# A change to a kernel

A Trainium2 kernel in raw Bass. Each change is traced through the code before it is run; then its result is given, and at the end why.

## The inputs

From the reference program:

~~~python
D_MODEL = 1024
BATCH = 1
SEQ = 512
DEPTH = 2
N_A_LAYERS = DEPTH // 2
N_B_LAYERS = DEPTH - N_A_LAYERS
EPS = 1e-5
N_MOD = 9
D_FF = 2816
FFN_HALF = 0.5
SSM_EXPAND = 2
D_INNER = SSM_EXPAND * D_MODEL
SSM_HEADDIM = 64
SSM_HEADS = D_INNER // SSM_HEADDIM
SSM_GROUPS = 8
SSM_STATE = 128
CONV_WIDTH = 4
CHUNK = 128
CONV_DIM = D_INNER + 2 * SSM_GROUPS * SSM_STATE
IN_PROJ_DIM = D_INNER + CONV_DIM + SSM_HEADS
ATT_HEADS = 16
KV_HEADS = 4
HEAD_DIM = 64
WINDOW = 128
kernel_name = "yoco_mamba2_swa_sink_macaron_adaln"
_drawn_inputs = setup_inputs
def setup_inputs(seed: int = 0) -> dict:
    key = jax.random.key(seed)
    ks = jax.random.split(key, 32)
    f32 = jnp.float32
    nrm = lambda k, shape, s: jax.random.normal(k, shape, f32) * s
    D = D_MODEL
    dt0 = jnp.exp(jax.random.uniform(ks[10], (N_A_LAYERS, SSM_HEADS), f32,
                                     np.log(1e-3), np.log(1e-1)))
    dt_bias = dt0 + jnp.log(-jnp.expm1(-dt0))
    return {
        "x": nrm(ks[0], (BATCH, SEQ, D), 1.0),
        "c": nrm(ks[1], (BATCH, D), 1.0),
        "ffn_norm_w": 1.0 + nrm(ks[2], (DEPTH, 2, D), 0.02),
        "ffn_w_gu": nrm(ks[3], (DEPTH, 2, D, 2 * D_FF), D ** -0.5),
        "ffn_w_down": nrm(ks[4], (DEPTH, 2, D_FF, D), D_FF ** -0.5),
        "mod_w": nrm(ks[5], (DEPTH, D, N_MOD * D), 0.5 * D ** -0.5),
        "mod_b": nrm(ks[6], (DEPTH, N_MOD * D), 0.02),
        "mix_norm_w": 1.0 + nrm(ks[7], (DEPTH, D), 0.02),
        "ssm_w_in": nrm(ks[8], (N_A_LAYERS, D, IN_PROJ_DIM), D ** -0.5),
        "ssm_conv_w": nrm(ks[9], (N_A_LAYERS, CONV_WIDTH, CONV_DIM), CONV_WIDTH ** -0.5),
        "ssm_conv_b": nrm(ks[11], (N_A_LAYERS, CONV_DIM), 0.02),
        "ssm_dt_bias": dt_bias,
        "ssm_a_log": jnp.log(jax.random.uniform(ks[12], (N_A_LAYERS, SSM_HEADS), f32, 1.0, 16.0)),
        "ssm_d": 1.0 + nrm(ks[13], (N_A_LAYERS, SSM_HEADS), 0.1),
        "ssm_norm_w": 1.0 + nrm(ks[14], (N_A_LAYERS, D_INNER), 0.02),
        "ssm_w_out": nrm(ks[15], (N_A_LAYERS, D_INNER, D), D_INNER ** -0.5),
        "kv_norm_w": 1.0 + nrm(ks[16], (D,), 0.02),
        "kv_mod_w": nrm(ks[17], (D, 2 * D), 0.5 * D ** -0.5),
        "kv_mod_b": nrm(ks[18], (2 * D,), 0.02),
        "w_kv": nrm(ks[19], (D, 2 * KV_HEADS * HEAD_DIM), D ** -0.5),
        "b_kv": nrm(ks[20], (2 * KV_HEADS * HEAD_DIM,), 0.02),
        "attn_w_q": nrm(ks[21], (N_B_LAYERS, D, ATT_HEADS * HEAD_DIM), D ** -0.5),
        "attn_b_q": nrm(ks[22], (N_B_LAYERS, ATT_HEADS * HEAD_DIM), 0.02),
        "attn_sinks": nrm(ks[23], (N_B_LAYERS, ATT_HEADS), 0.5),
        "attn_w_o": nrm(ks[24], (N_B_LAYERS, ATT_HEADS * HEAD_DIM, D), (ATT_HEADS * HEAD_DIM) ** -0.5),
        "attn_b_o": nrm(ks[25], (N_B_LAYERS, D), 0.02),
        "final_norm_w": 1.0 + nrm(ks[26], (D,), 0.02),
    }
def setup_inputs(seed=0):
    import zlib
    import numpy as np
    out = dict(_drawn_inputs(seed))
    spreads = {}
    factors = {'ffn_norm_w': 8.0,
     'mix_norm_w': 6.58,
     'ssm_conv_b': 21.217,
     'ssm_d': 200.0,
     'ssm_norm_w': 26.613,
     'kv_norm_w': 21.356,
     'kv_mod_b': 8.0,
     'b_kv': 64.0,
     'attn_b_q': 8.0,
     'attn_sinks': 200.0,
     'attn_b_o': 64.0,
     'final_norm_w': 23.397}
    for name, (base, spread) in spreads.items():
        noise = np.random.default_rng([zlib.crc32(name.encode()), seed]).standard_normal(out[name].shape)
        drawn = base * np.exp(spread * noise) if base else spread * noise
        out[name] = __import__('jax').numpy.asarray(drawn.astype(out[name].dtype))
    for name, factor in factors.items():
        out[name] = (out[name] * factor).astype(out[name].dtype)
    return out
~~~

## The kernel

This version passes the check below. Parts that the changes do not touch are left out, as marked.

~~~python
from contextlib import ExitStack
import concourse.bass as bass
from concourse import mybir
F32 = mybir.dt.float32
F32R = mybir.dt.float32r
ALU = mybir.AluOpType
ACT = mybir.ActivationFunctionType
AX = mybir.AxisListType
P = 128
D = 1024
T = 512
DT = D // P
# ... lines 13 to 15 left out
HEADS, GROUPS, HPG, HDIM = 32, 8, 4, 64
# ... lines 17 to 20 left out
RING = 4
ONE = 1
SLAB = 8 * P
# ... lines 24 to 41 left out
(M_SH1A, M_SC1A, M_G1A, M_SHMA, M_SCMA, M_GMA, M_SH2A, M_SC2A, M_G2A, M_KVSH, M_KVSC,
 M_SH1B, M_SC1B, M_G1B, M_SHMB, M_SCMB, M_GMB, M_SH2B, M_SC2B, M_G2B) = range(20)
NMOD = 20
# ... lines 45 to 54 left out
    _at += _n
NCOLS = _at
SSM_CONV = GROUPS * 4 * 5
NSSM = SSM_CONV + 16 + 16
# ... lines 59 to 65 stand in the diff
            return ctx.enter_context(nc.semaphore(name))
        def sb(stack, name, shape, dt=F32):
            return stack.enter_context(nc.sbuf_tensor(name, shape, dt))
        ones = sb(ctx, "ones", [P, P])
        eps = sb(ctx, "eps", [P, 1])
        spare = sb(ctx, "spare", [P, 17])
        cols = sb(ctx, "cols", [P, NCOLS])
        mod = sb(ctx, "mod", [P, NMOD, DT])
# ... lines 74 to 80 left out
        raw = sb(ctx, "raw", [P, RING, SLAB])
# ... lines 82 to 86 left out
        c_row = sb(ctx, "c_row", [P, D])
        def col(name):
            return cols[:, COLS[name][0]:COLS[name][1]]
        with ExitStack() as s:
            mod_raw = sb(s, "mod_raw", [P, 2, D])
            a_hi = sb(s, "a_hi", [P, FT, T], F32R)
            a_lo = sb(s, "a_lo", [P, FT, T], F32R)
        with ExitStack() as s:
# ... lines 95 to 100 stand in the diff
            xs = sb(s, "xs", [P, 2, 2, T])
            bc = sb(s, "bc", [P, 2, 2, T])
            zs = sb(s, "zs", [P, 2, T])
            with ExitStack() as r:
                sb(r, "gap1", [P, 3 * D])
# ... lines 106 to 111 left out
                after = sb(r, "after", [P, P])
# ... lines 113 to 128 left out
        with ExitStack() as s:
            k_all = sb(s, "k_all", [P, 2, T])
            v_all = sb(s, "v_all", [P, NCH, KV * HDIM])
            with ExitStack() as r:
                sb(r, "gap", [P, 2 * D])
# ... lines 134 to 146 left out
        bank = [ctx.enter_context(nc.psum_tensor(f"bank{i}", [P, T], F32)) for i in range(8)]
        raw_loaded = [sem(f"raw_loaded{i}") for i in range(RING)]
        w_hi, w_lo, slab_used = sem("w_hi"), sem("w_lo"), sem("slab_used")
        in_loaded, c_loaded, x_loaded = sem("in_loaded"), sem("c_loaded"), sem("x_loaded")
        ssm_loaded, att_loaded = sem("ssm_loaded"), sem("att_loaded")
        consts, c_ready = sem("consts"), sem("c_ready")
# ... lines 153 to 160 stand in the diff
        ss_step, sq_ready, x_ready, stat_done, rs_step = (
            sem("ss_step"), sem("sq_ready"), sem("x_ready"), sem("stat_done"), sem("rs_step"))
        t_ready, h_hi_ready, h_lo_ready = sem("t_ready"), sem("h_hi_ready"), sem("h_lo_ready")
        silu_done, a_ready, a_hi_ready, a_lo_ready = (
            sem("silu_done"), sem("a_ready"), sem("a_hi_ready"), sem("a_lo_ready"))
        out_ready, out_stored = sem("out_ready"), sem("out_stored")
        block = ctx.enter_context(nc.Block())
        def load_slab(sp, n, slot):
            sp.wait_ge(w_lo, n - RING + 1)
            sp.dma_start(raw[:, slot, :], w_stream[n]).then_inc(raw_loaded[slot], 16)
        def prep_hi(act, b4, l, width=SLAB):
            s = l % RING
            act.wait_ge(raw_loaded[s], 16 * (b4 + l // RING) + 16)
            act.wait_ge(slab_used, 4 * b4 + l + 1)
            nc.scalar.activation(w_hi_sb[:, s, 0:width], raw[:, s, 0:width], ACT.Copy).then_inc(w_hi, 1)
        def prep_lo(dve, b4, l, width=SLAB):
            s = l % RING
            dve.wait_ge(w_hi, 4 * b4 + l + 1)
            nc.vector.tensor_tensor(w_lo_sb[:, s, 0:width], raw[:, s, 0:width], w_hi_sb[:, s, 0:width],
                                    ALU.subtract).then_inc(w_lo, 1)
# ... lines 181 to 184 left out
        def use_slab(pe, b4, l, ps, m_hi, m_lo, k0=0, tiles=8, ktiles=8, ready=None):
            s = l % RING
            pe.wait_ge(w_lo, 4 * b4 + l + 1)
            for k in range(tiles):
# ... lines 189 to 191 left out
                mm = product3(ps, w_hi_sb[:, s, w], w_lo_sb[:, s, w], m_hi[:, k0 + k, :], m_lo[:, k0 + k, :],
                              k0 + k == 0, k0 + k == ktiles - 1)
            mm.then_inc(slab_used, 1)
# ... lines 195 to 200 left out
        def use_pair_half(pe, b4, l, banks, m_hi, m_lo, hf, ready=None, stat=None):
            for k in range(8):
# ... lines 203 to 207 left out
                for q in range(2):
# ... lines 209 to 211 left out
                    mm = product3(banks[q][:, half[hf]], w_hi_sb[:, s, w], w_lo_sb[:, s, w],
                                  m_hi[:, k, half[hf]], m_lo[:, k, half[hf]], k == 0, k == 7)
                    if k == 7 and hf == 1:
                        mm.then_inc(slab_used, 1)
        def use_pair(pe, b4, l, banks, m_hi, m_lo, ready=None):
            for k in range(8):
# ... lines 218 to 220 left out
                for q in range(2):
# ... lines 222 to 224 left out
                    mm = product3(banks[q][:, :], w_hi_sb[:, s, w], w_lo_sb[:, s, w], m_hi[:, k, :], m_lo[:, k, :],
                                  k == 0, k == 7)
                    if k == 7:
                        mm.then_inc(slab_used, 1)
        def mod_block(dve, v, j, first=False):
            if first:
                dve.wait_ge(first_loaded[8 * v + j], 16)
# ... lines 232 to 236 left out
            nc.vector.scalar_tensor_tensor(w, w, 1.0, c_row[:, :], ALU.mult, ALU.mult, accum_out=to).then_inc(mod_step, 1)
        def mod_collect(dve, v):
            dve.wait_ge(mod_step, 8 * v + 8)
            b = cols[:, COLS["modb"][0]:COLS["modb"][1]].rearrange("p (v j) -> p v j", j=DT)
            nc.vector.tensor_tensor(mod[:, v, :], mod[:, v, :], b[:, v, :], ALU.add).then_inc(mod_col, 1)
        def load_mod(sp, m, slot, first=False):
            if not first:
                sp.wait_ge(mod_step, m - 1)
            sp.dma_start(mod_raw[:, slot, :], w_mod[m]).then_inc(mod_loaded[slot], 16)
# ... lines 246 to 254 left out
        def add_square(dve, st, j):
            dve.wait_ge(sq_ready, ONE + x_before(st) + j)
            dve.wait_ge(ss_step, 9 * (st - 1) + j + 1)
            nc.vector.tensor_tensor(sumsq[:, :], sumsq[:, :], tmp[:, 0, :], ALU.add).then_inc(ss_step, 1)
        def stat_tensor(pe, st, hf):
            pe.wait_ge(ss_step, 9 * st)
            if hf == 1:
                pe.wait_ge(rs_step, rs_before(st) + 1)
# ... lines 263 to 266 left out
        def rstd_scalar(act, st, hf=None):
            at = slice(0, T) if hf is None else half[hf]
            done = 2 * (hf or 0) + rs_before(st)
            act.wait_ge(stat_done, done // 2 + 1)
            nc.scalar.activation(rstd[:, at], bank[6][:, at], ACT.Ln, bias=eps[:, 0:1], scale=1.0 / D).then_inc(rs_step, 1)
            act.wait_ge(rs_step, done + 1)
            nc.scalar.activation(rstd[:, at], rstd[:, at], ACT.Exp, scale=-0.5).then_inc(rs_step, 1)
        def columns_vector(dve, count, sc, w):
            nc.vector.scalar_tensor_tensor(scale_col[:, :], mod[:, sc, :], 1.0, w, ALU.add, ALU.mult).then_inc(col_step, 1)
# ... lines 276 to 280 left out
        def norm_vector(dve, st, hs, sh, hi, lo, hf=None, between=None):
# ... lines 282 to 284 left out
            def rest(j):
                dve.wait_ge(h_hi_ready, h0 + j + 1)
                nc.vector.scalar_tensor_tensor(lo[:, j, at], norm_tile(j, hf), mod[:, sh, j:j + 1], hi[:, j, at],
                                               ALU.add, ALU.subtract).then_inc(h_lo_ready, 1)
            dve.wait_ge(rs_step, rs_before(st) + (4 if hf == 1 or hf is None and st else 2))
            for j in range(DT):
                if h0 + j >= depth:
                    dve.wait_ge(h_lo_ready, h0 + max(j - depth + 1, 0))
                nc.vector.scalar_tensor_tensor(norm_tile(j, hf), x[:, j, at], scale_col[:, j:j + 1], rstd[:, at],
                                               ALU.mult, ALU.mult).then_inc(t_ready, 1)
                if j:
                    rest(j - 1)
                if between is not None:
                    between(j)
            rest(DT - 1)
        def norm_scalar(act, hs, sh, hi, hf=None, between=None):
            at = slice(0, T) if hf is None else half[hf]
            h0 = h_before[hs] + 8 * (hf or 0)
            for j in range(DT):
                act.wait_ge(t_ready, h0 + j + 1)
                nc.scalar.activation(hi[:, j, at], norm_tile(j, hf), ACT.Identity, bias=mod[:, sh, j:j + 1],
# ... lines 306 to 308 left out
        def first_norm_vector(dve):
            made = [0]
            def sum_of(v, j):
                mod_block(dve, v, j, first=True)
                made[0] += 1
            def collect(g):
                two = slice(2 * g, 2 * g + 2)
# ... lines 316 to 327 stand in the diff
                        dve.wait_ge(mod_step, made[0])
                    elif v == M_SC1A:
                        op.then_inc(first_step, 1)
                        dve.wait_ge(first_step, 1)
                    elif 2 * g + 2 == DT:
                        op.then_inc(mod_col, MOD_FIRST)
                op = nc.vector.scalar_tensor_tensor(scale_col[:, two], mod[:, M_SC1A, two], 1.0,
                                                    cols[:, w + 2 * g:w + 2 * g + 2], ALU.add, ALU.mult)
                if 2 * g + 2 == DT:
                    op.then_inc(col_step, 1)
                    dve.wait_ge(col_step, 1)
                else:
                    op.then_inc(first_step, 1)
                    dve.wait_ge(first_step, g + 2)
            def scaled(j):
                if j > 1:
                    dve.wait_ge(h_lo_ready, j - 1)
                nc.vector.scalar_tensor_tensor(norm_tile(j, None), x[:, j, :], scale_col[:, j:j + 1], rstd[:, :],
                                               ALU.mult, ALU.mult).then_inc(t_ready, 1)
            def rest(j):
                dve.wait_ge(h_hi_ready, j + 1)
                nc.vector.scalar_tensor_tensor(h_lo[:, j, :], norm_tile(j, None), mod[:, M_SH1A, j:j + 1], h_hi[:, j, :],
                                               ALU.add, ALU.subtract).then_inc(h_lo_ready, 1)
# ... lines 351 to 387 stand in the diff
                    prep_hi(act, n1 // 4, 1)
                if j == 3:
                    log_tables()
                if j == 4:
                    square_half(act, st, 1)
                if j in (5, 6):
                    prep_hi(act, n1 // 4, j - 3)
            rstd_scalar(act, st, 0)
            norm_scalar(act, hs, sh, hi, 0, between)
            rstd_scalar(act, st, 1)
            norm_scalar(act, hs, sh, hi, 1)
        def turn_over_vector(dve, st, hs, sh, hi, lo, n1, gate, late=False):
            def between(j):
                if j == 2 and late:
                    prep_lo(dve, n1 // 4, 1)
# ... lines 403 to 406 left out
            prep_lo(dve, n1 // 4, 2)
            prep_lo(dve, n1 // 4, 3)
            norm_vector(dve, st, hs, sh, hi, lo, 1)
        def update_half(dve, ps, gate, hf):
            nc.vector.scalar_tensor_tensor(x[:, DT - 1, half[hf]], ps[:, half[hf]], gate, x[:, DT - 1, half[hf]],
                                           ALU.mult, ALU.add).then_inc(x_ready, 1)
        def widths(l, spj):
            return 6 * P if spj == DOWN_SPJ and l % spj == spj - 1 else SLAB
        def last_tile_tensor(pe, n, spj, ps, m_hi, m_lo, ktiles, st, stat_after):
            for hf in range(2):
                for s in range(spj):
# ... lines 418 to 420 left out
                    for k in range(8 * s, min(8 * s + 8, ktiles)):
                        w = slice((k - 8 * s) * P, (k - 8 * s + 1) * P)
                        mm = product3(ps[hf][:, half[hf]], w_hi_sb[:, r, w], w_lo_sb[:, r, w],
# ... lines 424 to 426 left out
                    if hf == 1:
                        mm.then_inc(slab_used, 1)
                if hf == 0:
                    mm.then_inc(half_done, 1)
# ... lines 431 to 457 left out
        def project_vector(dve, n0, spj, gate, st, last=False, mod0=None):
            clear_sum(dve)
            for j in range(DT):
# ... lines 461 to 476 left out
                if j < DT - 1:
                    dve.wait_ge(slab_used, RING + n0 + (j + 1) * spj)
                    nc.vector.scalar_tensor_tensor(x[:, j, :], bank[4 + j % 2][:, :], gate(j), x[:, j, :],
                                                   ALU.mult, ALU.add).then_inc(x_ready, 1)
# ... lines 481 to 500 left out
                        turn(2 * v + part, mod0 + v, part)
                turn(turns - 1, None, 0)
        def down_mod(mod0):
# ... lines 504 to 510 stand in the diff
                w = slice(k * P, (k + 1) * P)
                for l in range(2 * u, 2 * u + 2):
                    if k == 0:
                        pe.wait_ge(w_lo, l + 1)
                    mm = product3(bank[l][:, :], w_hi_sb[:, l, w], w_lo_sb[:, l, w], h_hi[:, k, :], h_lo[:, k, :],
# ... lines 516 to 525 stand in the diff
            def turn(i, v, part, first=False):
                b4 = n0 // 4 + i
                ready = lambda j: pe.wait_ge(h_lo_ready, h_before[hs] + j + 1)
                if first and k == 0:
# ... lines 530 to 544 left out
        def ffn_scalar(act, k, n0, st, mod0=None, halved=False, last=False, between=None):
            def turn(i, v, part, first=False):
                b4 = n0 // 4 + i
                def preps(u):
                    prep_hi(act, b4, 2 * u + 2)
                    prep_hi(act, b4, 2 * u + 3)
                def leave(u):
# ... lines 552 to 554 left out
                    nc.scalar.activation(tmp[:, 0, :], bank[2 * u][:, :], ACT.Silu).then_inc(silu_done, 1)
                    act.wait_ge(a_ready, ONE + FT * k + f + 1)
                    nc.scalar.activation(a_hi[:, f, :], tmp[:, 1, :],
                                         ACT.Copy).then_inc(a_hi_ready, 1)
# ... lines 559 to 572 left out
        def ffn_vector(dve, k, n0, g, st, mod0, cols_before, halved=False, last=False, between=None):
            def turn(i, v, part, first=False):
# ... lines 575 to 584 left out
                def leave(u):
# ... lines 586 to 589 left out
                    nc.vector.tensor_tensor(tmp[:, 1, :], tmp[:, 0, :], bank[2 * u + 1][:, :],
                                            ALU.mult).then_inc(a_ready, 1)
# ... lines 592 to 609 left out
            nc.vector.tensor_scalar(gate_col[:, :], mod[:, g, :], 0.5, None, ALU.mult).then_inc(col_step, 1)
# ... lines 611 to 614 left out
        wdt_split, dtp_done, soft_act, soft_dve, dec_done = (
            sem("wdt_split"), sem("dtp_done"), sem("soft_act"), sem("soft_dve"), sem("dec_done"))
        ssm_consts = sem("ssm_consts")
        z_read, conv_init, conv_step = sem("z_read"), sem("conv_init"), sem("conv_step")
        silu_x, silu_z = sem("silu_x"), sem("silu_z")
        from_mid_ready = sem("from_mid_ready")
        acs_ready, sums_turned, rows_ready, rows_stored = (
            sem("acs_ready"), sem("sums_turned"), sem("rows_ready"), sem("rows_stored"))
        ends_ready, ends_spread, cd_ready = sem("ends_ready"), sem("ends_spread"), sem("cd_ready")
        first_sums, sums_loaded, decays_loaded = sem("first_sums"), sem("sums_loaded"), sem("decays_loaded")
        turned, fall_ready, el_ready, xd_ready = sem("turned"), sem("fall_ready"), sem("el_ready"), sem("xd_ready")
        g_ready, mixed, y_done, st_done, state_ready = (
            sem("g_ready"), sem("mixed"), sem("y_done"), sem("st_done"), sem("state_ready"))
        state_step, y_step = sem("state_step"), sem("y_step")
        gate_ready, gsq_ready, gsum_ready, gstat_done, grs_step = (
            sem("gate_ready"), sem("gsq_ready"), sem("gsum_ready"), sem("gstat_done"), sem("grs_step"))
        yn_ready, y_hi_ready, y_lo_ready = sem("yn_ready"), sem("y_hi_ready"), sem("y_lo_ready")
# ... lines 632 to 647 left out
        def scan_b_tensor(pe, g, pp, c):
# ... lines 649 to 651 left out
            for pair in range(2):
                for r in range(2):
                    mm = nc.tensor.matmul(y_bank(c, pair)[r * HDIM:(r + 1) * HDIM, :], x_dt[:, 2 * pair + r, :],
                                          el[:, c % 2, 2 * pair + r, :], start=True, stop=c == 0)
                if c:
                    for r in range(2):
                        mm = nc.tensor.matmul(y_bank(c, pair)[r * HDIM:(r + 1) * HDIM, :],
                                              state[:, pair, r * HDIM:(r + 1) * HDIM], decays[:, c - 1, 2 * pair + r, :],
                                              start=False, stop=True)
            mm.then_inc(y_done, 1)
# ... lines 662 to 664 left out
        def ssm_tensor(pe):
            n4 = S_IN // 4
            def steps_half(hf):
                for k in range(DT):
                    mm = product3(bank[4][0:HEADS, half[hf]], wdt_hi[:, k, :], wdt_lo[:, k, :],
# ... lines 670 to 678 left out
            def turn_steps(f):
                if f == 8 + 2:
                    pe.wait_ge(soft_act, 1)
                    pe.wait_ge(ssm_consts, 6)
                    for c in range(NCH):
                        mm = nc.tensor.transpose(bank[5][:, c * HEADS:(c + 1) * HEADS], rstd[0:HEADS, chunk[c]],
                                                 ident[0:HEADS, 0:HEADS])
                    mm.then_inc(dtp_done, 1)
# ... lines 687 to 706 left out
            def group_stat(g):
                pe.wait_ge(gsum_ready, g + 1)
                nc.tensor.matmul(stat_bank(g), ones[:, :], zs[:, 0, :], start=True, stop=True).then_inc(gstat_done, 1)
# ... lines 710 to 782 left out
        def conv_vector(dve, g, pp, t, ps):
            y = conv_tile(pp, t)
            dve.wait_ge(conv_init, 4 * g + t + 1)
            for back in range(1, 4):
                if back > 1:
                    dve.wait_ge(conv_step, 3 * (4 * g + t) + back - 1)
                nc.vector.scalar_tensor_tensor(y[:, back:], ps[:, 0:T - back], conv_cols(g, t, 3 - back),
                                               y[:, back:], ALU.mult, ALU.add).then_inc(conv_step, 1)
        def silu_tiles(act, g, pp, tiles):
            for t in tiles:
                act.wait_ge(conv_step, 3 * (4 * g + t + 1))
                nc.scalar.activation(conv_tile(pp, t), conv_tile(pp, t), ACT.Silu).then_inc(silu_x, 1)
# ... lines 795 to 1100 left out
        def kv_tensor(pe):
            n4 = S_KV // 4
            ready = lambda j: pe.wait_ge(h_lo_ready, h_before[3] + j + 1)
            for hf in range(2):
# ... lines 1105 to 1107 left out
                for c in range(2 * hf, 2 * hf + 2):
                    o = slice((c - 2 * hf) * 2 * P, (c - 2 * hf + 1) * 2 * P)
                    for k in range(DT):
                        w = slice(k * P, (k + 1) * P)
                        mm = product3(bank[2 + hf][:, o], hkv_hi[:, k, chunk[c]], hkv_lo[:, k, chunk[c]],
# ... lines 1113 to 1126 left out
        def kv_vector(dve):
# ... lines 1128 to 1132 left out
            for l in range(2):
                nc.vector.tensor_tensor(v_all[:, 2 * l:2 * l + 2, :], bank[2 + l][:, :].rearrange("p (c d) -> p c d", c=2),
                                        att_rows[:, 0:KV * HDIM].unsqueeze(1).broadcast_to([P, 2, KV * HDIM]),
                                        ALU.add).then_inc(v_ready, 1)
        att_consts, bq_ready, q_ready, gb_step = sem("att_consts"), sem("bq_ready"), sem("q_ready"), sem("gb_step")
        scored, masked, max_step = sem("scored"), sem("masked"), sem("max_step")
        exp_ready, sink_exp, den_step = sem("exp_ready"), sem("sink_exp"), sem("den_step")
        normed, probs_turned, pt_ready = sem("normed"), sem("probs_turned"), sem("pt_ready")
        o_done, o_hi_ready, o_lo_ready = sem("o_done"), sem("o_hi_ready"), sem("o_lo_ready")
        early_done, early_added, late_done = sem("early_done"), sem("early_added"), sem("late_done")
        UNITS = 2 * DT
        EARLY = 6
# ... lines 1145 to 1148 left out
        def att_tensor(pe):
            n4 = S_Q // 4
            ready = lambda j: pe.wait_ge(h_lo_ready, h_before[5] + j + 1)
            def scores(u):
# ... lines 1153 to 1159 left out
                for b in range(2):
                    blk = 2 * hf + b
                    for ab in range(2):
                        h = heads_of(ab)
                        mm = nc.tensor.matmul(bank[4 + ab][:, 2 * P * b + first_keys(u, b):2 * P * (b + 1)],
                                              q_all[h, t, blk * P:(blk + 1) * P],
                                              k_all[h, t // 4, max(blk - 1, 0) * P:(blk + 1) * P], start=True, stop=True)
                        if b == 1:
                            mm.then_inc(scored, 1)
            def turn(u):
# ... lines 1170 to 1172 left out
                for ab in range(2):
                    for b in range(2):
                        for part in range(2):
                            if part == 0 and first_keys(u, b):
                                continue
                            mm = nc.tensor.transpose(bank[6 + ab][:, (2 * b + part) * P:(2 * b + part + 1) * P],
                                                     probs[:, u % 4, 2 * ab + b, part * P:(part + 1) * P], ident_a[:, :])
                    mm.then_inc(probs_turned, 1)
            def values(u):
# ... lines 1182 to 1189 left out
                for b in range(2):
                    blk = 2 * hf + b
                    for part in range(2):
                        if blk + part == 0:
                            continue
                        for ab in range(2):
                            kv = 2 * (t // 4) + ab
                            mm = nc.tensor.matmul(bank[2 + t % 2][heads_of(ab), blk * P:(blk + 1) * P],
# ... lines 1198 to 1200 left out
                mm.then_inc(o_done, 1)
            def query_steps(t, k0, k1):
# ... lines 1203 to 1205 left out
                for k in range(k0, k1):
                    w = slice(k * P, (k + 1) * P)
                    mm = product3(bank[t % 2][:, :], w_hi_sb[:, t % RING, w], w_lo_sb[:, t % RING, w],
                                  h_hi[:, k, :], h_lo[:, k, :], k == 0, k == 7)
                if k1 == 8:
                    mm.then_inc(slab_used, 1)
# ... lines 1212 to 1216 left out
            def step(i):
# ... lines 1218 to 1227 left out
                mm = output_step(j // 2, j, k, bank[j % 2], k == 0, k == 3)
                if k == 3:
                    mm.then_inc(slab_used if j % 2 else early_done, 1)
            def late_steps(j, k0, k1):
# ... lines 1232 to 1235 left out
                for k in range(k0, k1):
                    mm = output_step(EARLY // 2 + j // 2, j, k, bank[4 + j % 2], k == 4, k == 7)
                if k1 == 8:
                    mm.then_inc(slab_used if j % 2 else late_done, 1)
# ... lines 1240 to 1268 left out
        def att_scalar(act):
# ... lines 1270 to 1274 left out
            def exponentials(u):
                st = stat4[:, u % 4, :, :]
                act.wait_ge(max_step, 3 * u + 3)
                for m in range(4):
                    p = probs[:, u % 4, m, first_keys(u, m % 2):]
                    nc.scalar.activation(p, p, ACT.Exp, bias=st[:, 1, m:m + 1],
                                         accum_out=st[:, 3, m:m + 1]).then_inc(exp_ready, 1)
                nc.scalar.activation(st[:, 2, :], st[:, 2, :], ACT.Exp).then_inc(sink_exp, 1)
            def turned(u):
                lo = first_keys(u, 0)
                for ab in range(2):
                    act.wait_ge(probs_turned, 2 * u + ab + 1)
                    nc.scalar.activation(probs_t[:, ab, :, :].rearrange("p n q -> p (n q)")[:, lo:],
                                         bank[6 + ab][:, lo:], ACT.Copy).then_inc(pt_ready, 1)
            def output_hi(t):
                act.wait_ge(o_done, ONE + 2 * t + 2)
                nc.scalar.activation(o_hi[:, t, :], bank[2 + t % 2][:, :], ACT.Copy).then_inc(o_hi_ready, 1)
# ... lines 1292 to 1323 left out
        PREP_AT = {0: 6, 2: 7, 3: 8, 4: 9, 6: 10, 8: 11, 11: 12, 14: 13}
        def att_vector(dve):
# ... lines 1326 to 1328 left out
            nc.vector.tensor_scalar(bq8[:, :], cols[:, b:b + DT], HDIM ** -0.5, None, ALU.mult).then_inc(bq_ready, 1)
            nc.vector.tensor_tensor(gb_o[:, :], mod[:, M_GMB, :], col("b_o"), ALU.mult).then_inc(gb_step, 1)
            nc.vector.tensor_scalar(less_sinks[:, :], sinks, -1.0, None, ALU.mult)
            def mask_and_max(u):
# ... lines 1333 to 1337 left out
                for ab in range(2):
                    dve.wait_ge(scored, ONE + 2 * u + ab + 1)
                    nc.vector.tensor_tensor(probs[:, u % 4, 2 * ab:2 * ab + 2, :].rearrange("p b k -> p (b k)")[:, lo:],
                                            bank[4 + ab][:, lo:], mask[:, :, :].rearrange("p b k -> p (b k)")[:, lo:],
                                            ALU.add).then_inc(masked, 1)
# ... lines 1343 to 1349 left out
                nc.vector.tensor_tensor(four(2), by_tile(sinks), four(1), ALU.add).then_inc(max_step, 1)
            def normalise(u):
# ... lines 1352 to 1354 left out
                nc.vector.tensor_tensor(st[:, 4, :], st[:, 3, :], st[:, 2, :], ALU.add).then_inc(den_step, 1)
# ... lines 1356 to 1358 left out
                for m in range(4):
                    p = probs[:, u % 4, m, first_keys(u, m % 2):]
                    op = nc.vector.tensor_scalar(p, p, st[:, 5, m:m + 1], None, ALU.mult)
# ... lines 1362 to 1366 left out
            def add_early(j):
# ... lines 1368 to 1373 left out
                nc.vector.scalar_tensor_tensor(x[:, j, :], bank[j % 2][:, :], mod[:, M_GMB, j:j + 1], x[:, j, :],
                                               ALU.mult, ALU.add).then_inc(early_added, 1)
            prep_lo(dve, n4, 4)
            dve.wait_ge(att_consts, 6)
            mask_and_max(0)
            prep_lo(dve, n4, 5)
            mask_and_max(1)
            normalise(0)
            for u in range(UNITS):
                if u + 2 < UNITS:
                    mask_and_max(u + 2)
                if u + 1 < UNITS:
                    normalise(u + 1)
                if u > 0 and u % 2 == 0:
# ... lines 1388 to 1395 stand in the diff
            clear_sum(dve)
            dve.wait_ge(early_added, EARLY)
            for j in range(DT):
                if j in (2, 4, 6):
                    prep_lo(dve, n4, 14 + j // 2)
                add_square(dve, 5, j)
                if j == DT - 1:
                    dve.wait_ge(half_done, 5)
                    update_half(dve, bank[5], mod[:, M_GMB, j:j + 1], 0)
# ... lines 1405 to 1411 left out
                nc.vector.scalar_tensor_tensor(x[:, j, :], bank[4 + j % 2][:, :], mod[:, M_GMB, j:j + 1], x[:, j, :],
                                               ALU.mult, ALU.add).then_inc(x_ready, 1)
        mods0 = MOD_FIRST
        mods1 = MOD_FIRST + MOD_FFN
        @block.sync
        def _(sp):
# ... lines 1418 to 1436 stand in the diff
                load_slab(sp, n, n % RING)
            def slabs_and_mods(n0, m0, halved):
                def gu_turn(i, blocks):
# ... lines 1440 to 1468 left out
            sp.dma_start(ssm_cols[:, :], ssm_cols_in).then_inc(ssm_loaded, 16)
            sp.dma_start(wdt[:, :, :].rearrange("p k h -> p (k h)"), w_dt).then_inc(ssm_loaded, 16)
            sp.dma_start(ssm_rows[:, :], ssm_rows_in.partition_broadcast(P)).then_inc(ssm_loaded, 16)
            slabs_and_mods(6, 8 * mods0 + 2, True)
            for n in range(S_IN + 6, S_OUT + RING):
                load_slab(sp, n, n % RING)
                at = n - S_IN
                if at == 9:
                    sp.wait_ge(rows_stored, 32)
                    load_sums(sp, 0, slice(0, 1), first_sums)
                    load_sums(sp, 0, slice(1, NCH), sums_loaded)
                    load_decays(sp, 0)
                g, l = (at - 14) // 6, (at - 14) % 6
                if at >= 14 and g < last_group and l == (g == 0):
                    sp.wait_ge(el_ready, 4 * g + 4)
                    load_sums(sp, g + 1, slice(0, NCH), sums_loaded)
# ... lines 1485 to 1494 left out
            sp.dma_start(att_rows[:, :], att_rows_in.partition_broadcast(P)).then_inc(att_loaded, 16)
# ... lines 1496 to 1504 left out
        def _(pool):
            nc.gpsimd.memset(ones[:, :], 1.0).then_inc(slab_used, RING)
            nc.gpsimd.memset(eps[:, :], EPS).then_inc(consts, 1)
# ... lines 1508 to 1513 stand in the diff
            nc.gpsimd.affine_select(out=after[:, :], in_=after[:, :], compare_op=ALU.is_ge, fill=1.0, base=0,
                                    pattern=[[1, P]], channel_multiplier=-1).then_inc(ssm_consts, 1)
            nc.gpsimd.affine_select(out=upto[:, :], in_=upto[:, :], compare_op=ALU.is_ge, fill=0.0, base=0,
# ... lines 1517 to 1527 stand in the diff
            for n in (0, 2):
                none = probs[:, n, :, :].rearrange("p (a b) k -> p a b k", a=2)[:, :, 0, 0:P]
                op = nc.gpsimd.memset(none, MASKED)
# ... lines 1531 to 1536 left out
            pool.wait_ge(att_consts, 5)
            nc.gpsimd.affine_select(out=mask[:, :, :], in_=mask[:, :, :], compare_op=ALU.is_ge, fill=MASKED, base=P,
                                    pattern=[[0, 2], [-1, 2 * P]], channel_multiplier=1).then_inc(att_consts, 1)
        @block.scalar
# ... lines 1541 to 1564 stand in the diff
            ssm_scalar(act)
            turn_over_scalar(act, 2, 2, M_SH2A, h_hi, S_FFN1)
            ffn_scalar(act, 1, S_FFN1, 3, mods1, halved=True)
            turn_over_scalar(act, 3, 3, M_KVSH, hkv_hi, S_KV, late=True)
# ... lines 1569 to 1574 left out
            rstd_scalar(act, 6, 0)
            square_half(act, 6, 1)
            rstd_scalar(act, 6, 1)
        @block.vector
        def _(dve):
            dve.wait_ge(c_ready, 1)
# ... lines 1581 to 1587 left out
            turn_over_vector(dve, 2, 2, M_SH2A, h_hi, h_lo, S_FFN1, mod[:, M_GMA, DT - 1:DT])
# ... lines 1589 to 1597 left out
            turn_over_vector(dve, 5, 6, M_SH2B, h_hi, h_lo, S_FFN3, mod[:, M_GMB, DT - 1:DT])
            ffn_vector(dve, 3, S_FFN3, M_G2B, 6, None, 10, halved=True, last=True)
            w = COLS["nw_final"][0]
            for hf in range(2):
                dve.wait_ge(rs_step, rs_before(6) + 2 * hf + 2)
                for j in range(DT):
                    nc.vector.scalar_tensor_tensor(x[:, j, half[hf]], x[:, j, half[hf]], cols[:, w + j:w + j + 1],
                                                   rstd[:, half[hf]], ALU.mult, ALU.mult).then_inc(out_ready, 1)
                    if hf == 0 and j == 3:
                        dve.wait_ge(slab_used, RING + SLABS)
                        update_half(dve, bank[7], gate, 1)
# ... lines 1609 to 1621 stand in the diff
            kv_tensor(pe)
            ffn_tensor(pe, 2, S_FFN2, 4, 4)
            att_tensor(pe)
            ffn_tensor(pe, 3, S_FFN3, 6, 6, halved=True)
            stat_tensor(pe, 6, 1)
def lay_out(i):
    import numpy as np
    def tiles(w):
        kt, nt = w.shape[0] // P, w.shape[1] // P
        return np.ascontiguousarray(w.reshape(kt, P, nt, P).transpose(2, 1, 0, 3)).reshape(nt, P, kt * P)
    def cut(w, per):
        n, _, width = w.shape
        full = np.zeros((n, P, per * SLAB), w.dtype)
        full[:, :, :width] = w
        return full.reshape(n, P, per, SLAB).transpose(0, 2, 1, 3).reshape(n * per, P, SLAB)
    def ffn(layer, half):
        gu = i["ffn_w_gu"][layer, half]
        pairs = np.stack([tiles(gu[:, :FF]), tiles(gu[:, FF:])], 1).reshape(GU_SLABS, P, SLAB)
        return [pairs, cut(tiles(i["ffn_w_down"][layer, half]), DOWN_SPJ)]
    def columns(v):
        return v.reshape(-1, P).T
# ... lines 1643 to 1654 left out
    feats = np.concatenate([np.arange(HDIM) + h * HDIM for h in heads])
    w_o = tiles(i["attn_w_o"][0][feats])
    w_o = np.concatenate([w_o[:6].reshape(3, 2, P, 2, 4 * P).transpose(3, 0, 2, 1, 4).reshape(6, P, SLAB), w_o[6:]])
    stream = np.concatenate(
        ffn(0, 0) + [np.stack(order), w_out.reshape(OUT_SLABS, P, SLAB)] + ffn(0, 1) + [tiles(i["w_kv"])] + ffn(1, 0)
        + [tiles(i["attn_w_q"][0][:, feats]), w_o] + ffn(1, 1))
    mods = np.concatenate([i["mod_w"][0], i["kv_mod_w"], i["mod_w"][1]], 1)
    w_mod = np.ascontiguousarray(mods.T).reshape(NMOD * DT, P, D)
    mod_b = np.concatenate([i["mod_b"][0], i["kv_mod_b"], i["mod_b"][1]])
    w_dt = np.ascontiguousarray(w_in[:, -HEADS:].reshape(DT, P, HEADS).transpose(1, 0, 2)).reshape(P, DT * HEADS)
    cols = np.concatenate([columns(v) for v in (
# ... lines 1666 to 1668 left out
    taps = np.concatenate([i["ssm_conv_w"][0], i["ssm_conv_b"]], 0).reshape(5, 32, P)
    taps = np.stack([np.stack(group_order(taps.transpose(1, 2, 0), g)) for g in range(GROUPS)])
    ssm_cols = np.concatenate([taps.transpose(2, 0, 1, 3).reshape(P, SSM_CONV),
                               columns(np.repeat(i["ssm_d"][0], HDIM)), columns(i["ssm_norm_w"][0])], 1)
# ... lines 1673 to 1679 stand in the diff
    import numpy as np
    import concourse.bacc as bacc
    from concourse.bass_utils import run_bass_kernel_spmd
    arrays = lay_out({k: np.asarray(v) for k, v in inputs.items()})
# ... lines 1684 to 1686 left out
    trunk(nc, *args, out)
    r = run_bass_kernel_spmd(nc, [arrays], core_ids=[0])
    got = r.results[0]["trunk_out"]
    return got.transpose(2, 1, 0).reshape(1, T, D)
~~~

## The check

Each version is built for the chip and then run in the instruction-level simulator with its race detector on. The run must end, and the outputs must be finite and agree with the reference within bounds. A version can fail by a data race, a semaphore race, a deadlock, NaN or inf, wrong values, a read of memory that it has not written, or a refusal by the build. The simulator fills memory that was never written with NaN and refuses most reads of bytes that still belong to an earlier tile.

## Change 1, to the kernel above

~~~diff
--- before.py
+++ after.py
@@ -59,7 +59,7 @@
 NROWS_S = 2 * HEADS
 NROWS_A = KV * HDIM + QH
 FIRST_LINE = 1248
-def trunk(nc, w_stream, w_mod, w_dt, x_in, c_in, cols_in, ssm_cols_in, ssm_rows_in, att_rows_in, out):
+def trunk(nc, w_stream, w_mod, w_first, w_dt, x_in, c_in, c_32_in, cols_in, ssm_cols_in, ssm_rows_in, att_rows_in, out):
     ctx = ExitStack()
     with ctx:
         def sem(name):
@@ -95,6 +95,8 @@
             sb(s, "gap0", [P, 2 * D])
             first_mod = sb(s, "first_mod", [P, 8 * MOD_FIRST, D])
             first_sq = sb(s, "first_sq", [P, DT, T])
+            c_32 = sb(s, "c_32", [P, DT, 32])
+            shift_row = sb(s, "shift_row", [P, 2, 2 * P])
         with ExitStack() as s:
             y_hi = sb(s, "y_hi", [P, 16, T], F32R)
             y_lo = sb(s, "y_lo", [P, 16, T], F32R)
@@ -153,8 +155,9 @@
         mod_loaded = [sem("mod_loaded0"), sem("mod_loaded1")]
         first_loaded = [sem(f"first_loaded{i}") for i in range(8 * MOD_FIRST)]
         first_sq_ready = sem("first_sq_ready")
-        x_rest_loaded = sem("x_rest_loaded")
-        first_product, first_shift, first_step = sem("first_product"), sem("first_shift"), sem("first_step")
+        x_rest_loaded, c_32_loaded, quarter_row = sem("x_rest_loaded"), sem("c_32_loaded"), sem("quarter_row")
+        first_step = sem("first_step")
+        rows_made, rows_copied, shift_turned = sem("rows_made"), sem("rows_copied"), sem("shift_turned")
         mod_step, mod_col = sem("mod_step"), sem("mod_col")
         col_step = sem("col_step")
         half_done = sem("half_done")
@@ -316,12 +319,13 @@
                 b = cols[:, COLS["modb"][0]:COLS["modb"][1]].rearrange("p (v j) -> p v j", j=DT)
                 w = COLS["nw_ffn0"][0]
                 if g:
-                    dve.wait_ge(first_shift, 2 * g)
+                    dve.wait_ge(shift_turned, g)
                 else:
                     dve.wait_ge(in_loaded, 16)
                 dve.wait_ge(mod_step, made[0])
                 for v in (M_SH1A, M_SC1A):
-                    op = nc.vector.tensor_tensor(mod[:, v, two], mod[:, v, two], b[:, v, two], ALU.add)
+                    made_in = bank[6 + g % 2][:, 0:2] if g and v == M_SH1A else mod[:, v, two]
+                    op = nc.vector.tensor_tensor(mod[:, v, two], made_in, b[:, v, two], ALU.add)
                     if v == M_SC1A and g:
                         made[0] += 2
                         op.then_inc(mod_step, 2)
@@ -351,37 +355,21 @@
             for v in (M_SC1A, M_SH1A):
                 sum_of(v, 0)
                 sum_of(v, 1)
-            prep_lo(dve, 0, 0)
-            prep_lo(dve, 0, 1)
             collect(0)
-            sum_of(M_SC1A, 2)
-            sum_of(M_SC1A, 3)
             dve.wait_ge(rs_step, 2)
-            scaled(0)
-            prep_lo(dve, 0, 2)
-            rest(0)
-            scaled(1)
-            prep_lo(dve, 0, 3)
-            rest(1)
-            collect(1)
-            scaled(2)
-            sum_of(M_SC1A, 4)
-            rest(2)
-            scaled(3)
-            sum_of(M_SC1A, 5)
-            rest(3)
-            collect(2)
-            scaled(4)
-            sum_of(M_SC1A, 6)
-            rest(4)
-            scaled(5)
-            sum_of(M_SC1A, 7)
-            rest(5)
-            collect(3)
-            scaled(6)
-            scaled(7)
-            rest(6)
-            rest(7)
+            for b in range(DT // 2):
+                if b:
+                    sum_of(M_SC1A, 2 * b)
+                    sum_of(M_SC1A, 2 * b + 1)
+                    collect(b)
+                scaled(2 * b)
+                if b < 2:
+                    prep_lo(dve, 0, 2 * b)
+                scaled(2 * b + 1)
+                if b < 2:
+                    prep_lo(dve, 0, 2 * b + 1)
+                rest(2 * b)
+                rest(2 * b + 1)
         def turn_over_scalar(act, st, hs, sh, hi, n1, late=False):
             def between(j):
                 if j == 0 and late:
@@ -504,7 +492,7 @@
             return None if mod0 is None else mod0 + MOD_GU
         def keep_warm(pe, count):
             for _ in range(count):
-                nc.tensor.matmul(bank[6][:, 0:P], ones[:, :], ones[:, :], start=True, stop=True)
+                nc.tensor.matmul(bank[7][:, 0:P], ones[:, :], ones[:, :], start=True, stop=True)
         def first_quad(pe):
             def pair_step(u, k):
                 pe.wait_ge(h_lo_ready, k + 1)
@@ -516,10 +504,36 @@
                                   k == 0, k == 7)
                     if k == 7:
                         mm.then_inc(slab_used, 1)
-            for k in range(DT):
-                pair_step(0, k)
-                if k > 1:
+            def shift_rows(b):
+                pe.wait_ge(first_loaded[2 * b], 16)
+                if b == 1:
+                    pe.wait_ge(c_ready, 2)
+                if b == 3:
+                    pe.wait_ge(rows_copied, 1)
+                w = first_mod[:, 2 * b:2 * b + 2, :].rearrange("p j d -> p (j d)")
+                for k in range(DT):
+                    g = slice(32 * (k % 4), 32 * (k % 4) + 32)
+                    mm = nc.tensor.matmul(bank[4 + b % 2][g, 0:2 * P], c_32[:, k, :], w[:, k * 2 * P:(k + 1) * 2 * P],
+                                          start=k < 4, stop=k >= 4)
+                mm.then_inc(rows_made, 1)
+            def shift_columns(b):
+                pe.wait_ge(rows_copied, b)
+                for t in range(2):
+                    mm = nc.tensor.matmul(bank[6 + b % 2][:, t:t + 1], shift_row[:, b % 2, t * P:(t + 1) * P],
+                                          spare[:, 16:17], start=True, stop=True)
+                mm.then_inc(shift_turned, 1)
+            pair_step(0, 0)
+            shift_rows(1)
+            pair_step(0, 1)
+            shift_columns(1)
+            for b in range(2, DT // 2 + 1):
+                for k in (2 * b - 2, 2 * b - 1):
+                    pair_step(0, k)
                     pair_step(1, k - 2)
+                    if b < DT // 2 and k % 2 == 0:
+                        shift_rows(b)
+                if b < DT // 2:
+                    shift_columns(b)
             pair_step(1, 6)
             pair_step(1, 7)
         def ffn_tensor(pe, k, n0, hs, st, mod0=None, halved=False):
@@ -1388,8 +1402,8 @@
                     output_lo(u // 2 - 1)
                 if u in (9, 10, 11, 13, 14):
                     add_early((9, 10, 11, 13, 14).index(u))
-                if u in PREP_AT:
-                    prep_lo(dve, n4, PREP_AT[u])
+                if u - 1 in PREP_AT:
+                    prep_lo(dve, n4, PREP_AT[u - 1])
             add_early(EARLY - 1)
             output_lo(DT - 1)
             prep_lo(dve, n4, 14)
@@ -1418,19 +1432,29 @@
             sp.dma_start(c_row[:, :], c_in.partition_broadcast(P)).then_inc(c_loaded, 16)
             def load_first(m):
                 sp.dma_start(first_mod[:, m, :], w_mod[m]).then_inc(first_loaded[m], 16)
-            load_first(DT)
-            load_first(DT + 1)
+            sp.dma_start(c_32[:, :, :].rearrange("p k m -> p (k m)"), c_32_in).then_inc(c_32_loaded, 16)
             for part, loaded in enumerate((x_loaded, x_rest_loaded)):
                 sp.dma_start(x[:, 4 * part:4 * part + 4, :].rearrange("p j t -> p (j t)"),
                              x_in[:, 4 * T * part:4 * T * (part + 1)]).then_inc(loaded, 16)
+            def first_slab(n):
+                sp.dma_start(raw[:, n, :], w_stream[n]).then_inc(raw_loaded[n], 16)
+            def first_shifts(b):
+                sp.dma_start(first_mod[:, 2 * b:2 * b + 2, :].rearrange("p j d -> p (j d)"),
+                             w_first[b - 1]).then_inc(first_loaded[2 * b], 16)
+            load_first(DT)
+            load_first(DT + 1)
             sp.dma_start(cols[:, :], cols_in).then_inc(in_loaded, 16)
             load_first(0)
             load_first(1)
-            for j in range(2, DT):
-                if j < 6:
-                    sp.dma_start(raw[:, j - 2, :], w_stream[j - 2]).then_inc(raw_loaded[j - 2], 16)
-                load_first(DT + j)
-                load_first(j)
+            first_slab(0)
+            first_slab(1)
+            for b in range(1, DT // 2):
+                first_shifts(b)
+                load_first(DT + 2 * b)
+                load_first(DT + 2 * b + 1)
+                if b == 1:
+                    first_slab(2)
+                    first_slab(3)
             for m in range(2):
                 load_mod(sp, 8 * MOD_FIRST + m, m, first=True)
             for n in (4, 5):
@@ -1508,6 +1532,11 @@
             for n, starts_at_one in enumerate((sq_ready, a_ready, a_lo_ready, y_lo_ready, gstat_done, q_ready, scored, masked,
                                                o_done, o_lo_ready)):
                 nc.gpsimd.memset(spare[:, n:n + 1], 0.0).then_inc(starts_at_one, 1)
+            nc.gpsimd.memset(spare[:, 16:17], 0.0).then_inc(quarter_row, 1)
+            pool.wait_ge(quarter_row, 1)
+            for g in range(4):
+                nc.gpsimd.memset(spare[32 * g:32 * g + 1, 16:17], 1.0).then_inc(quarter_row, 1)
+                pool.wait_ge(quarter_row, g + 2)
             for m, fill in ((after, 0.0), (upto, 1.0), (ident, 0.0)):
                 nc.gpsimd.memset(m[:, :], fill).then_inc(ssm_consts, 1)
             pool.wait_ge(ssm_consts, 3)
@@ -1517,11 +1546,6 @@
                                     pattern=[[1, P]], channel_multiplier=-1).then_inc(ssm_consts, 1)
             nc.gpsimd.affine_select(out=ident[:, :], in_=ident[:, :], compare_op=ALU.not_equal, fill=1.0, base=0,
                                     pattern=[[-1, P]], channel_multiplier=1).then_inc(ssm_consts, 1)
-            pool.wait_ge(c_ready, 1)
-            for j in range(2, DT):
-                pool.wait_ge(first_loaded[j], 16)
-                nc.gpsimd.tensor_tensor(first_mod[:, j, :], first_mod[:, j, :], c_row[:, :],
-                                        ALU.mult).then_inc(first_product, 1)
             pool.wait_ge(slab_used, RING + S_Q)
             nc.gpsimd.memset(mask[:, :, :], 0.0).then_inc(att_consts, 1)
             nc.gpsimd.memset(ident_a[:, :], 0.0).then_inc(att_consts, 1)
@@ -1541,24 +1565,27 @@
         def _(act):
             act.wait_ge(c_loaded, 16)
             nc.scalar.activation(c_row[:, :], c_row[:, :], ACT.Silu).then_inc(c_ready, 1)
+            act.wait_ge(c_32_loaded, 16)
+            nc.scalar.activation(c_32[:, :, :], c_32[:, :, :], ACT.Silu).then_inc(c_ready, 1)
             log_tables()
-            def shift(j):
-                act.wait_ge(first_product, j - 1)
-                nc.scalar.activation(first_mod[:, j, :], first_mod[:, j, :], ACT.Copy,
-                                     accum_out=mod[:, M_SH1A, j:j + 1]).then_inc(first_shift, 1)
             for j in range(DT):
                 act.wait_ge(x_loaded if j < 4 else x_rest_loaded, 16)
                 nc.scalar.activation(first_sq[:, j, :], x[:, j, :], ACT.Square).then_inc(first_sq_ready, 1)
             act.wait_ge(consts, 1)
+            rstd_scalar(act, 0)
             prep_hi(act, 0, 0)
             prep_hi(act, 0, 1)
-            rstd_scalar(act, 0)
-            prep_hi(act, 0, 2)
+            def copy_rows(b):
+                act.wait_ge(rows_made, b)
+                if b == 3:
+                    act.wait_ge(shift_turned, 1)
+                nc.scalar.activation(shift_row[:, b % 2, :], bank[4 + b % 2][:, 0:2 * P], ACT.Copy).then_inc(rows_copied, 1)
             def between(j):
-                if j == 0:
+                if j in (1, 3, 5):
+                    copy_rows(j // 2 + 1)
+                if j == 1:
+                    prep_hi(act, 0, 2)
                     prep_hi(act, 0, 3)
-                if j < 6:
-                    shift(j + 2)
             norm_scalar(act, 0, M_SH1A, h_hi, None, between)
             ffn_scalar(act, 0, S_FFN0, 1, mods0, halved=True, between=lambda: wdt_scalar(act))
             turn_over_scalar(act, 1, 1, M_SHMA, h_hi, S_IN, late=True)
@@ -1609,13 +1636,13 @@
         @block.tensor
         def _(pe):
             pe.wait_ge(slab_used, RING)
-            keep_warm(pe, 24)
             for j in range(DT):
                 pe.wait_ge(first_sq_ready, j + 1)
                 mm = nc.tensor.matmul(bank[6][:, :], ones[:, :], first_sq[:, j, :], start=(j == 0), stop=(j == DT - 1))
             mm.then_inc(stat_done, 1)
-            pe.wait_ge(rs_step, 1)
+            pe.wait_ge(rs_step, 2)
             keep_warm(pe, 16)
+            pe.wait_ge(quarter_row, 5)
             ffn_tensor(pe, 0, S_FFN0, 0, 1, mods0, halved=True)
             ssm_tensor(pe)
             ffn_tensor(pe, 1, S_FFN1, 2, 3, mods1, halved=True)
@@ -1673,7 +1700,10 @@
     ssm_rows = np.concatenate([i["ssm_dt_bias"][0], i["ssm_a_log"][0]])
     att_rows = np.concatenate([i["b_kv"][KV * HDIM:], i["attn_sinks"][0][np.array(heads)]])
     x_t = np.ascontiguousarray(i["x"][0].T.reshape(DT, P, T).transpose(1, 0, 2)).reshape(P, DT * T)
-    return {"w_stream": stream, "w_mod": w_mod, "w_dt": w_dt, "x_in": x_t, "c_in": np.ascontiguousarray(i["c"][0]),
+    w_first = np.ascontiguousarray(mods[:, 2 * P:D].reshape(DT, P, 3, 2 * P).transpose(2, 1, 0, 3)).reshape(3, P, 2 * D)
+    c_32 = np.repeat(columns(i["c"][0]), 32, axis=1)
+    return {"w_stream": stream, "w_mod": w_mod, "w_first": w_first, "w_dt": w_dt, "x_in": x_t,
+            "c_in": np.ascontiguousarray(i["c"][0]), "c_32_in": np.ascontiguousarray(c_32),
             "cols_in": np.ascontiguousarray(cols),
             "ssm_cols_in": np.ascontiguousarray(ssm_cols), "ssm_rows_in": ssm_rows, "att_rows_in": att_rows}
 def kernel(**inputs):
~~~

### Trace

1. Diff, in order.
- Signature: `w_first` and `c_32_in` added.
- SBUF: `c_32` [P,8,32] and `shift_row` [P,2,256] follow `first_sq`.
- Semaphores: `c_32_loaded`, `quarter_row`, `rows_made`, `rows_copied`, `shift_turned` come in; `first_product` and `first_shift` go.
- `collect(g)` for g>0 takes the shift from `bank[6 + g % 2][:, 0:2]`.
- The vector order of the first norm becomes a loop over b.
- `keep_warm` moves to bank 7.
- `first_quad` gains `shift_rows` (banks 4/5) and `shift_columns` (banks 6/7).
- The attention loop uses `u - 1 in PREP_AT`.
- Sync load order changes; Pool fills `spare[:, 16:17]` and drops its products; ACT gains `copy_rows`; PE drops one warm-up and waits for `rs_step` 2 and `quarter_row` 5; the host builds the two arrays.

2. Host layout. `mods[:, 2 * P:D]` is 768 columns, reshaped (8,128,3,256) and transposed to [3, p, k, 256]. So `w_first[b-1]` holds shift tiles 2b and 2b+1, with k*256 offsets in a row of 2048, matching `w[:, k * 2 * P:...]`. `c_32` repeats column k 32 times, matching [P,8,32]. The dict order equals the signature order; the lines that form `args` are left out.

3. Memory of the new tensors. After `gap0` (8192 B), `first_mod` takes 65536 B and `first_sq` 16384 B, so `c_32` is at 81920..82944 and `shift_row` at 82944..84992. The overlaid `a_hi`/`a_lo` begin after `mod_raw`, also 8192 B; with FT = 22 tiles of 2048 B they reach 90112, so the new bytes lie in `a_lo` tiles 18 and 19. Does anything early use those bytes? The scan stack has 32768+32768+8192+8192+4096 = 86016, plus `gap1` 12288 = 98304, which is exactly the end of `a_lo`, so `after`, written early by Pool, starts beyond, and `upto` and `ident` likely do too. `a_lo[18]` comes long after `collect(3)`, which waits `shift_turned` 3, an increment behind every PE read of `c_32` and `shift_row`. `a_hi` tiles 4..15 overlay the loaded `first_mod[2:8]`; ACT itself has waited `rows_made` 3 by then. No overlap hazard.

4. `shift_rows` arithmetic. Each matmul has stationary [128,32], moving [128,256] and output 32 partitions at 32*(k%4). `start=k < 4` opens quadrants 0..3 one by one, and k=4..7 add. Does a later start erase an earlier quadrant's bits? The Trainium skill's PSUM page says that the clear covers the bank only in the quadrants written, so the four groups are independent. All 128 rows become written. `shift_columns` multiplies by a column that is 1 at partitions 0, 32, 64 and 96 and 0 elsewhere, so one row of each quadrant is summed and the result is [128,1] per tile t. That is the full sum over 1024.

5. Writers of the new operands. `c_32`: the DMA gives `c_32_loaded` 16, ACT applies Silu and raises `c_ready` to 2, and PE waits 2 at b=1. The weights: one DMA adds 16 to `first_loaded[2 * b]`; `load_first` no longer touches 2..7, so there is one incrementer. `spare` column 16: one memset, a wait, then four memsets each followed by a wait, 5 in all, and PE waits 5. The body of `log_tables` is left out, and users of `spare` may be among the lines left out; the printed Pool loop takes columns 0..9 only.

6. Banks. Bank 6 holds the statistic, read twice at most by `rstd_scalar`; PE waits `rs_step` 2 before going on. `keep_warm` on bank 7 precedes the columns in PE order and has no reader.
- b=1: rows bank 5, columns bank 7. b=2: bank 4, bank 6. b=3: bank 5, bank 7.
- Rows b=3 overwrite bank 5: `pe.wait_ge(rows_copied, 1)` covers ACT's read.
- `shift_row` slot 1 is rewritten at b=3: `act.wait_ge(shift_turned, 1)` covers PE's read.
- Columns b=3 overwrite bank 7, read by `collect(1)`: PE has passed `pair_step(0, 4)`, needing `h_lo_ready` 5, and DVE issues `rest(4)` after `collect(1)`, whose second add is itself waited through `mod_step`. ACT and DVE are strict FIFO per that page.
- Pair steps use banks 0..3 only, so they do not meet these.
- The last `collect(3)` read of bank 7 precedes `rest(6)`, which `pair_step(0, 6)` awaits.

7. Can the new cycle lock? First trip: ACT does rstd, prep 0 and 1, norm j=0 and j=1 (t_ready 1 and 2 come from `scaled(0)`, `scaled(1)`), so `h_hi_ready` is 2. DVE's `prep_lo` 0 and 1 need `w_hi` 1 and 2, already made; `rest(0)`, `rest(1)` follow. PE runs `pair_step(0, 0)` with `w_lo` 2 and `h_lo_ready` 1, then `shift_rows(1)`. ACT's `copy_rows(1)` meets `rows_made` 1, then prepares slabs 2 and 3 with initial `slab_used` 4. PE issues `pair_step(0, 1)` and columns, so `shift_turned` is 1, and DVE's `collect(1)` goes on.

8. Middle and last trips, with b as in PE's loop. b=2: on DVE `scaled(2)`, `prep_lo` 2 with `w_hi` 3, `scaled(3)`, `prep_lo` 3, rests need `h_hi_ready` 3 and 4, which ACT gives before `copy_rows(2)` at j=3. PE: `pair_step(0, 2)` at `h_lo_ready` 3, `pair_step(1, 0)` at `w_lo` 4, `shift_rows(2)`, k=3, columns with `rows_copied` 2. b=3 repeats with j=5. b=4 does k=6 and 7 without shifts. All three counters end at 3; nothing waits for more.

9. Counts. `mod_step`: 4 sums at `collect(0)`; then 6 to 8, 10 to 12, 14 to 16, equal to 8*MOD_FIRST as before. `scaled(j)` waits `h_lo_ready` j-1, enough for a two-deep `norm_tile`. The add has one PSUM input and an SBUF `b`, which is legal. Mod columns 2..7 are freshly written, not read first; ACT reads them only after `t_ready`, behind the add.

10. Sync and slabs. `first_slab(0..3)` fills unused slots, and slab 4 waits `w_lo` 1, which depends on nothing queued after it. No circle.

11. `PREP_AT` shifted: keys 0..14 map to u=1..15, all below UNITS=16, so all eight slabs are split in order. Slab 6 at u=1 follows `mask_and_max(3)`, which needs query tile 1; slab 7 at u=3; slab 8 at u=4, ahead of `add_early(0)` at u=9; slab 10 at u=7, ahead of u=14; slab 13 at u=15. ACT's raw slab 10 needs `prep_lo` 6, done at u=1, ahead of its own u=6. The bodies of `step` are left out, but the tile numbering leaves slack.

12. Weighing. No printed line gives a fault. The riskiest new access is the b=3 reuse of bank 5, `shift_row` slot 1 and bank 7, closed by `rows_copied` 1, `shift_turned` 1 and `h_lo_ready` 5. Unseen users of `spare` column 16, if any, remain a small doubt. A pass is expected.

Verdict before the run: it passes the check (chance of passing: 82 in 100).

### Result

The version passed the check. It also gave the right result on a Trainium2 chip.

## Why change 1 passed

A near version failed with a data race:

~~~text
RaceCondition: Serialization hazard (Pool instruction with Q7 core 0 writing SBUF partitions 32-47 then Pool instruction with Q7 core 2 writing SBUF partitions 32-47): the earlier instruction is Pool instruction #19 and engine Pool is only synchronized with Pool instructions through #17 when the current instruction issues; two Q7 cores both reading, or both writing, the same 16 SBUF partitions at the same time can corrupt data and hang the Pool engine (seen on trn2 hardware). Make the Pool engine wait for the earlier instruction's completion before it issues the current one.
Earlier instruction:
[cut]
~~~

From that version to this one:

~~~diff
--- before.py
+++ after.py
@@ -1537,4 +1537,5 @@
             for g in range(4):
                 nc.gpsimd.memset(spare[32 * g:32 * g + 1, 16:17], 1.0).then_inc(quarter_row, 1)
+                pool.wait_ge(quarter_row, g + 2)
             for m, fill in ((after, 0.0), (upto, 1.0), (ident, 0.0)):
                 nc.gpsimd.memset(m[:, :], fill).then_inc(ssm_consts, 1)
~~~

The place most easily broken is Pool's fill of `spare[:, 16:17]`. Each `nc.gpsimd.memset(spare[32 * g:32 * g + 1, 16:17], 1.0)` starts at partition 32g, so, with cores counted from the operand's start, core 0 writes it. The full-height memset before it and the `after` memset behind it start at 0, so core 2 serves partitions 32-47 there.

The GPSIMD page of the Trainium skill says that consecutive Pool instructions are no barrier between Q7 cores. The message gives the deciding rule: two cores must not both write the same 16 partitions unless the earlier instruction's completion has been waited for.

The near version lacks only `pool.wait_ge(quarter_row, g + 2)`. Its message names core 0 and then core 2 on 32-47, with Pool synchronized through #17 and #19 the earlier writer. The later instruction is cut; the pair is likely the g=1 memset and the first full memset, of `after`. The g=0 memset would raise no such pair, since core 0 also serves partitions 0-15 of `after`.

Here the last trip waits for 5, so all four one-row memsets are complete before `after` is filled. `pool.wait_ge(quarter_row, 1)` orders the full-height memset of column 16 before them. PE's own wait for 5 orders only the later read.

The trace in hindsight. The forecast was right. Step 5 came nearest, counting "four memsets each followed by a wait, 5 in all", but never asked what those waits prevent between Q7 cores; it left the real risk unnamed. Steps 6 to 8 soundly close the bank reuse and the circular waits.

Step 3 is false in "is at 81920..82944" and "82944..84992": 8192 + 65536 + 16384 = 90112, so the ranges are 90112..91136 and 91136..93184. "they reach 90112" is also false: 98304. Tiles 18 and 19 are right.

Step 11's "ahead of its own u=6" speaks of ACT, whose loop is left out, so the printed code does not show it; the diff moves key 6 to u=7 on DVE only.

Steps 5 and 11 left open whether users of `spare` were left out, and leaned on the left-out bodies of `step`; the pass settles those doubts for the check.

To carry over. When a change adds Pool writes that start at partition 32, 64 or 96 beside full-height Pool writes, check that a completion wait or an explicit drain separates them, even where the bytes differ, because different Q7 cores may serve the same 16 partitions.
